# Two transformer layers with latent, sliding-window, delta-rule and cross attention

A Trainium2 kernel in raw Bass, and a series of changes to it. Each change is traced through the code, then its result is given.

The kernel places its tiles at fixed byte offsets in SBUF, so tiles of different phases share bytes. Each engine has a `Queue`; `do` appends an instruction, returns, when it is given a signal, a token made of a semaphore name and its count, and turns the tokens it is given into `wait_ge` entries ahead of the instruction, unless its queue has already waited for that count. `gemm` multiplies operands split into high and low parts on TensorE, into two pairs of PSUM banks, and calls an evacuation function for each finished chunk. Norms, rope, bias, softmax, convolution and delta-rule steps are generators in `bg`, which `pump()` advances between matmul groups and which take the other four PSUM banks from `Banks`. The engines are ordered only by these tokens, and a generator's tokens exist only once its step has been emitted.

## The inputs

The reference program's inputs, by name, type and shape:

~~~text
x: float32 [1, 256, 2048]
positions: int32 [1, 256]
rel_bias: float32 [32, 16]
attn_norm: float32 [1, 2048]
w_in: float32 [1, 2048, 2368]
q_a_norm: float32 [1, 512]
w_q_b: float32 [1, 512, 1536]
kv_a_norm: float32 [1, 512]
w_kv_b: float32 [1, 512, 2048]
sinks: float32 [1, 16]
w_out: float32 [1, 2048, 2048]
mlp_norm: float32 [1, 2048]
w_up: float32 [1, 2048, 8192]
w_down: float32 [1, 8192, 2048]
final_norm: float32 [2048]
mem_2: float32 [1, 256, 2048]
norm_mix_g_2: float32 [1, 2048]
w_in_2: float32 [1, 2048, 6160]
dn_conv_w_2: float32 [1, 4, 3072]
dn_a_log_2: float32 [1, 8]
dn_dt_bias_2: float32 [1, 8]
dn_norm_g_2: float32 [1, 128]
cf_dw_w_2: float32 [1, 31, 1024]
cf_dw_b_2: float32 [1, 1024]
cf_ln_g_2: float32 [1, 1024]
cf_ln_b_2: float32 [1, 1024]
w_out_2: float32 [1, 2048, 2048]
norm_xa_g_2: float32 [1, 2048]
norm_mem_g_2: float32 [1, 2048]
xa_wq_2: float32 [1, 2048, 2048]
xa_wk_2: float32 [1, 2048, 2048]
xa_wv_2: float32 [1, 2048, 2048]
xa_wo_2: float32 [1, 2048, 2048]
norm_mlp_g_2: float32 [1, 2048]
mlp_w1_2: float32 [1, 2048, 8192]
mlp_w2_2: float32 [1, 8192, 2048]
norm_final_g_2: float32 [2048]
~~~

## The kernel

This version passes the check below. Parts that the changes do not touch are left out, as marked.

~~~python
from contextlib import ExitStack
import numpy as np
import concourse.bass as bass
from concourse import mybir
P = 128
F32 = mybir.dt.float32
F32R = mybir.dt.float32r
BF16 = mybir.dt.bfloat16
I32 = mybir.dt.int32
ALU = mybir.AluOpType
ACT = mybir.ActivationFunctionType
AX = mybir.AxisListType.X
ADD, SUB, MUL, MAX, MIN = ALU.add, ALU.subtract, ALU.mult, ALU.max, ALU.min
NEG = -1.0e30
EPS = 1e-6
LOW = -87.0
D = 2048
KT = D // P
TWO_PI = 2.0 * np.pi
C1 = 6.28125
C2 = float(np.float32(np.round((TWO_PI - C1) * 2.0**22) / 2.0**22))
C3 = float(TWO_PI - C1 - C2)
MAGIC = 1.5 * 2.0**23
NW = 3
NR = 4
LEVELS = (1, 2, 4, 8, 16, 32, 64)
CONST_COLS = {}
# ... lines 28 to 54 left out
class Queue:
    def __init__(self, prog, name):
        self.prog, self.name, self.ops, self.seen = prog, name, [], {}
    def do(self, fn, waits=(), sig=None, inc=1):
        for w in flat(waits):
            name, value = w
            if self.seen.get(name, 0) < value:
                self.seen[name] = value
                self.ops.append((None, name, value))
        tok = None
        if sig is not None:
            assert self.prog.owner.setdefault(sig, self.name) == self.name
            self.prog.count[sig] = self.prog.count.get(sig, 0) + inc
            tok = (sig, self.prog.count[sig])
        self.ops.append((fn, sig, inc))
        return tok
# ... lines 71 to 78 left out
class Prog:
# ... lines 80 to 83 left out
    def run(self, ctx):
        nc = self.nc
        sems = {n: ctx.enter_context(nc.semaphore(n)) for n in self.count}
        block = ctx.enter_context(nc.Block())
        def body(q):
            def emit(eng):
                for fn, sig, val in q.ops:
                    if fn is None:
                        eng.wait_ge(sems[sig], val)
                    elif sig is None:
                        fn(eng)
                    else:
                        fn(eng).then_inc(sems[sig], val)
            return emit
        block.sync(body(self.sync))
        block.gpsimd(body(self.pool))
        block.scalar(body(self.act))
        block.vector(body(self.dve))
        block.tensor(body(self.pe))
class Stage:
    def __init__(self, p, name):
        self.p, self.name = p, name
    def act(self, out, in_, func, *w, **kw):
        return self.p.act.do(lambda e: e.activation(out, in_, func, **kw), w, self.name + "_a")
    def tt(self, out, a, b, op, *w):
        return self.p.dve.do(lambda e: e.tensor_tensor(out, a, b, op), w, self.name + "_v")
    def ptt(self, out, a, b, op, *w):
        return self.p.pool.do(lambda e: e.tensor_tensor(out, a, b, op), w, self.name + "_g")
    def ts(self, out, a, s1, op0, *w, s2=None, op1=None):
        if op1 is None:
            return self.p.dve.do(lambda e: e.tensor_scalar(out, a, s1, None, op0), w, self.name + "_v")
        return self.p.dve.do(lambda e: e.tensor_scalar(out, a, s1, s2, op0, op1), w, self.name + "_v")
    def stt(self, out, a, s, b, op0, op1, *w, accum_out=None):
        return self.p.dve.do(lambda e: e.scalar_tensor_tensor(out, a, s, b, op0, op1, accum_out=accum_out),
                             w, self.name + "_v")
    def red(self, out, a, op, *w):
        return self.p.dve.do(lambda e: e.tensor_reduce(out, a, AX, op), w, self.name + "_v")
    def copy(self, out, a, *w):
        return self.p.dve.do(lambda e: e.tensor_copy(out, a), w, self.name + "_v")
    def pred(self, out, mask, data, *w):
        return self.p.dve.do(lambda e: e.copy_predicated(out, mask, data), w, self.name + "_v")
    def recip(self, out, a, *w):
        return self.p.dve.do(lambda e: e.reciprocal(out, a), w, self.name + "_v")
    def vset(self, out, c, *w):
        return self.p.dve.do(lambda e: e.memset(out, c), w, self.name + "_v")
# ... lines 129 to 133 left out
class Banks:
    def __init__(self, aps):
        self.aps, self.ready = aps, [(i, []) for i in range(len(aps))]
    def get(self):
        i, toks = self.ready.pop(0)
        return i, self.aps[i], toks
    def free(self, i, *toks):
        self.ready.append((i, list(toks)))
def rr(*gens):
    gens = list(gens)
    while gens:
        for g in list(gens):
            if next(g, "end") == "end":
                gens.remove(g)
        yield
def chain(*gens):
    for g in gens:
        yield from g
def drain(g):
    for _ in g:
        pass
def build(nc, A, out):
    p = Prog(nc)
    base = -(-nc.sbuf_base // 64) * 64
    at = [base]
    def place(name, shape, dt, offset=None):
        n = int(np.prod(shape[1:])) * (2 if dt == BF16 else 4)
# ... lines 161 to 166 left out
    WH, _ = place("WH", [P, NR, 1024], F32R)
    WL, _ = place("WL", [P, NR, 1024], F32R)
# ... lines 169 to 172 left out
    CST, _ = place("CST", [P, ncc], F32)
    COL1, _ = place("COL1", [P, 128], F32)
    COL2, _ = place("COL2", [P, 3], F32)
    DNW, _ = place("DNW", [P, 96], F32)
    CFW, _ = place("CFW", [P, 248], F32)
    IDB, _ = place("IDB", [P, P], BF16)
    RBB, _ = place("RBB", [P, 3, 64], BF16)
    SINK, _ = place("SINK", [P, 16], F32)
    ALOG, _ = place("ALOG", [P, 16], F32)
    CS, _ = place("CS", [P, 2, 2, 32], F32)
    SM, _ = place("SM", [P, 576], F32)
    JK, _ = place("JK", [P, 512], F32)
    ar0 = at[0]
    sm_at = [0]
    def small(n):
        a = SM[:, sm_at[0]:sm_at[0] + n]
        sm_at[0] += n
        assert sm_at[0] <= 576
        return a
    def arena(name, shape, off, dt=F32):
        return place(name, shape, dt, ar0 + off)[0]
    def inht(name, shape, off, dt=F32):
        return place(name, shape, dt, ht0 + off)[0]
    def inh(name, shape, off, dt=F32):
# ... lines 197 to 202 left out
    ps = [nc.alloc_psum_tensor(f"ps{i}", [P, 512], F32) for i in range(8)]
    G = [[ps[0], ps[1]], [ps[2], ps[3]]]
    banks = Banks([t[:, :] for t in ps[4:]])
    def dma(q, o, i, *w, sig):
        return q.do(lambda e: e.dma_start(o, i), w, sig, 16)
    plan, order = [], []
    def add_gemm(key, W, kts, chunks, segs=None):
        nk = kts[1] - kts[0]
        if segs is None:
            segs = [(ci, 0, nk) for ci in range(len(chunks))]
        seen, full = {}, []
        for ci, ka, kb in segs:
            first = ci not in seen
            seen[ci] = seen.get(ci, 0) + kb - ka
            full.append((ci, ka, kb, first, seen[ci] == nk))
            c0, w = chunks[ci]
            for k0 in range(kts[0] + ka, kts[0] + kb, 4):
                plan.append((W, k0, c0, w))
        order.append((key, chunks, full))
# ... lines 222 to 260 left out
    def gemm(key, X, xtok, evac):
        k, chunks, segs = order[state["gemm"]]
        assert k == key, (k, key)
        state["gemm"] += 1
        gset = {}
        for ci, ka, kb, first, last_seg in segs:
            c0, w = chunks[ci]
            if first:
                gset[ci] = state["gset"]
                state["gset"] ^= 1
            gs = gset[ci]
            tok = None
            for k2 in range(ka, kb, 2):
                i = state["half"]
                split_to(i + NR - 1)
                state["half"] += 1
                for kt in (k2, k2 + 1):
                    while xtok[kt] is None:
                        assert bg
                        pump()
                for kk in range(2):
                    kt = k2 + kk
                    wh, wl = (t[:, i % NR, kk * w:(kk + 1) * w] for t in (WH, WL))
                    start, stop = first and kt == ka, last_seg and kt == kb - 1
                    for tb in range(2):
                        o = G[gs][tb][:, 0:w]
                        xh, xl = X(0, kt)[:, tb * P:(tb + 1) * P], X(1, kt)[:, tb * P:(tb + 1) * P]
                        ready = (split_tok[i], xtok[kt], gfree[gs][tb] if start else None)
                        last = kk == 1 and tb == 1
                        st_g.mm(o, xh, wh, ready, start=start, stop=False, sig=False)
                        st_g.mm(o, xh, wl, start=False, stop=False, sig=False)
                        tok = st_g.mm(o, xl, wh, start=False, stop=stop, sig=last)
                pe_free[i] = tok
                pump()
            if last_seg:
                gfree[gs] = evac(ci, c0, w, [G[gs][tb][:, 0:w] for tb in range(2)], tok)
        return tok
    def cols(a, b):
        return [(c, min(512, b - c)) for c in range(a, b, 512)]
    up_chunks = [[(e * 1024, 512), (e * 1024 + 512, 512)] for e in range(8)]
    add_gemm("w_in", A["w_in"], (0, KT), [(1024, 512), (1536, 512), (2048, 320), (0, 512), (512, 512)])
    QKV = ["q0", "q1", "kv0", "kv1", "q2", "kv2", "kv3"]
    for key in QKV:
        c = 512 * int(key[-1])
        add_gemm(key, A["w_q_b" if key[0] == "q" else "w_kv_b"], (0, 4), [(c, 512)])
    add_gemm("w_out", A["w_out"], (0, KT), cols(0, D),
             [(0, 8, 16), (1, 8, 16), (0, 0, 8), (1, 0, 8), (2, 0, 16), (3, 0, 16)])
    def plan_mlp(tag, up, down):
# ... lines 309 to 325 left out
    x_v = A["x"].rearrange("a (b p) n -> p (a b) n", p=P)
    q = p.sync
    GR = arena("GR", [112, P], 60416)
    GR2 = arena("GR2", [P, 3, P], 60928)
    PI = arena("PI", [P, 2 + 256], 62464, I32)
    RBF = arena("RBF", [P, 64], 63552)
    RB1 = arena("RB1", [P, 2, 64], 63808)
    PR = arena("PR", [2, P], 64320, I32)
    GR3 = arena("GR3", [3, P], 64832)
    GRA = arena("GRA", [16, P], 65344)
    PF = inht("PF", [P, 2 + 256], 29824)
    st0 = Stage(p, "prep")
    t_c = dma(q, CST[:, 0:c1], A["consts"][:, 0:c1], sig="ld_const")
    t_a = dma(q, GRA[:, :], A["attn_norm"].rearrange("(k p) -> k p", p=P), sig="ld_gain0")
    t_x = []
    def load_x(c):
        t_x.append(dma(q, H[:, :, c * 512:(c + 1) * 512], x_v[:, :, c * 512:(c + 1) * 512], sig=f"ld_x{c}"))
    load_x(0)
    load(0)
# ... lines 345 to 422 left out
    def newton(st, r, x, t, scale, *w):
        a = st.ts(x, x, scale, MUL, w, s2=EPS, op1=ADD)
        b = st.stt(t, r, -0.5, r, MUL, MUL, w)
        b = st.tt(t, t, x, MUL, a, b)
        return st.stt(r, t, 1.5, r, ADD, MUL, b)
    jk = [None]
    def rsqrt_of(st, rs, ss, lv, scale, *w):
        a = st.act(lv, ss, ACT.Ln, w, t_c, scale=scale, bias=cst("eps"))
        a = st.act(rs, lv, ACT.Exp, a, scale=-0.5)
        return newton(st, rs, ss, lv, scale, a)
    def square_sum(st, src, dst, *w):
        jk[0] = st.act(JK[:, 0:src.shape[-1]], src, ACT.Square, w, jk[0], accum_out=dst)
        return jk[0]
    class Norm:
        def __init__(self, name, src, kts, gain, dst, done, row_gain=None, squared=False):
# ... lines 438 to 441 left out
            self.sq, self.seen, self.tok = [], 0, None
        def chunk(self, c, toks, dfree=None):
            st, src = self.st, [self.src(tb, c) for tb in range(2)]
            while not gains(self.gain):
                yield
            t_gain = gains(self.gain)
            if self.row_gain is not None:
                row, t_row = self.row_gain
                for tb in range(2):
                    a = square_sum(st, src[tb], self.sums[1][:, tb, c:c + 1], toks[tb])
                    self.sq.append(a)
                    toks[tb] = st.tt(src[tb], src[tb], row[:, c * 512:(c + 1) * 512], MUL, toks[tb], a, t_row)
            for pr in range(2):
                bi, bk, bf = banks.get()
                for q in range(2):
                    for tb in range(2):
                        o = (2 * pr + q) * P
                        t = st.tr(bk[:, q * 256 + tb * P:q * 256 + (tb + 1) * P], src[tb][:, o:o + P], ident, toks[tb],
                                  bf, t_c, sig=(q == 1 and tb == 1))
                k0 = 4 * c + 2 * pr
                for kt in (k0, k0 + 1):
                    h = st.act(self.dst(0, kt), bk[:, (kt - k0) * 256:(kt - k0 + 1) * 256], ACT.Copy, t, dfree, t_gain,
                               scale=g1(self.gain, kt))
                for kt in (k0, k0 + 1):
                    self.done[kt] = st.stt(self.dst(1, kt), bk[:, (kt - k0) * 256:(kt - k0 + 1) * 256],
                                           g1(self.gain, kt), self.dst(0, kt).bitcast(F32), MUL, SUB, h, dfree, t_gain)
                banks.free(bi, self.done[k0 + 1], h)
                if pr == 0:
                    yield
            for tb in range(2):
                self.sq.append(square_sum(st, src[tb], self.sums[0][:, tb, c:c + 1], toks[tb]))
            self.seen += 1
            if self.seen == self.n:
                yield
                self.tok = self.scale()
            yield
# ... lines 478 to 513 left out
    PC = arena("PC", [P, 2, 1024], 8192 - 8192)
    PS = arena("PS", [P, 2, 1344], 8192)
    BIAS = arena("BIAS", [P, 16, 2, P], 18944)
    CT = arena("CT", [P, 2, 8, 256], 35328, F32R)
    KD = arena("KD", [P, 2, 2, 2, 64], 51712)
    KRT = arena("KRT", [P, 256], 53760)
    RT = arena("RT", [P, 4, 256], 54784)
    TMP = arena("TMP", [P, 2, P], 58880)
    CC = inht("CC", [P, 64, 33], 16384, BF16)
    OH = inht("OH", [P, 64, 32], 20608, BF16)
    OHT = inht("OHT", [P, 2, 1024], 24704, BF16)
    ND = inht("ND", [P, 2, P], 28800)
    stb = Stage(p, "bias")
    t_bias = [None]
    def gen_angles():
        st = Stage(p, "rope0")
        ang, n, nh, nl, r, c = (RT[:, i // 2, (i % 2) * 128:(i % 2) * 128 + 64].rearrange("p (b k) -> p b k", b=2)
                                for i in range(6))
        for tb in range(2):
            a = st.ts(ang[:, tb, :], cst("inv"), PF[:, tb:tb + 1], MUL, t_pf, t_c, t_c2)
        a = st.ts(n, ang, float(1.0 / TWO_PI), MUL, a, s2=MAGIC, op1=ADD)
        a = st.ts(n, n, MAGIC, SUB, a)
        a = st.ts(nh, n, 1.0 / 4096.0, MUL, a, s2=MAGIC, op1=ADD)
        a = st.ts(nh, nh, MAGIC, SUB, a, s2=4096.0, op1=MUL)
        a = st.tt(nl, n, nh, SUB, a)
        yield
        src = ang
        for cc in (C1, C2, C3):
            for part in (nh, nl):
                a = st.stt(r, part, -cc, src, MUL, ADD, a)
                src = r
        a = st.ts(r, r, 3.1415925, MIN, a, s2=-3.1415925, op1=MAX)
        b = st.ts(c, r, float(np.pi / 2), ADD, a)
        d = st.ts(ang, c, float(np.pi), ALU.is_gt, b, s2=-float(TWO_PI), op1=MUL)
        d = st.tt(c, c, ang, ADD, d)
        d = st.ts(c, c, 3.1415925, MIN, d, s2=-3.1415925, op1=MAX)
        st.act(CS[:, 1, :, :], r, ACT.Sin, a)
        t_cs[0] = st.act(CS[:, 0, :, :], c, ACT.Sin, d)
        p.act.do(lambda e: e.preload_act_table_set("natural_log_exp_and_others"))
        yield
    t_cs = [None]
    def gen_bias():
        yield from gen_angles()
        st = stb
        a = st.ts(ND[:, 0, :], PF[:, 2:130], -1.0, MUL, t_pf, s2=PF[:, 0:1], op1=ADD)
        b = st.ts(ND[:, 1, :], PF[:, 2:130], -1.0, MUL, s2=PF[:, 1:2], op1=ADD)
        c = st.ts(TMP[:, 0, :], PF[:, 130:258], -1.0, MUL, s2=PF[:, 1:2], op1=ADD)
        b = st.pred(ND[:, 1, :], cst("ge").bitcast(I32), TMP[:, 0, :], b, c, t_c2)
        a = st.ts(ND[:, :, :], ND[:, :, :], 0.0, MAX, a, b)
# ... lines 563 to 566 left out
        def above(k, *w):
            blk, hf = todo[k]
            nd = ND[:, blk, hf * 64:hf * 64 + 64].unsqueeze(2).to_broadcast([P, 64, 33])
            thr = cst("bounds").unsqueeze(1).to_broadcast([P, 64, 33])
            return st.tt(CC[:, :, :], nd, thr, ALU.is_ge, a, w)
        def onehot(c, free):
            return st.tt(OH[:, :, :], CC[:, :, 0:32], CC[:, :, 1:33], SUB, c, free)
        c = above(0)
        yield
        o = onehot(c, None)
        yield
        for k, (blk, hf) in enumerate(todo):
            ev = []
            for g2 in range(2):
                bi, bk, bf = banks.get()
                bb = bk.bitcast(BF16)
                for g in range(8):
                    k0 = (g2 * 8 + g) * 4
                    t = st.tr(bb[:, g * P:(g + 1) * P], OH[:, k0:k0 + 4, :].rearrange("p k j -> p (k j)"),
                              IDB[:, :], o, bf, t_idb, sig=(g == 7))
                e = st.act(OHT[:, g2, :], bb, ACT.Copy, t, oht_free)
                ev.append(e)
                banks.free(bi, e)
# ... lines 590 to 615 left out
    def ev_win(ci, c0, w, acc, tok):
        st = Stage(p, "evwin")
        res = []
        ci = (ci + 2) % 5
        for tb in range(2):
            dst = PC[:, tb, c0:c0 + w] if ci < 2 else PS[:, tb, c0 - 1024:c0 - 1024 + w]
            pre = n_in.ready()
            e = (st.act(dst, acc[tb], ACT.Copy, tok, pre, scale=n_in.rs[:, 0:1]) if tb == 0
                 else st.ts(dst, acc[tb], n_in.rs[:, 1:2], MUL, tok, pre))
            res.append(e)
            tok_p[(ci, tb)] = e
        if ci in (0, 1):
            bg.insert(0, n_c[ci].chunk(0, list(res)))
        return res
    tok_c = [[None] * 4, [None] * 4]
    n_c = [Norm(f"ln_c{ci}", lambda tb, c, o=512 * ci: PC[:, tb, o:o + 512], 4, nm,
                lambda part, kt, o=4 * ci: CT[:, part, o + kt, :], tok_c[ci])
           for ci, nm in enumerate(("q_a_norm", "kv_a_norm"))]
    Q = inht("Q", [P, 2, 1536], 0)
    KV = inht("KV", [P, 2, 2048], 12288)
    st2 = Stage(p, "rope")
    st3 = Stage(p, "swa")
    QST = inh("QST", [P, 8, 256], 0)
    KTD = inh("KTD", [P, 2, 256], 8192)
    PTS2 = [[inh(f"PTS0{i}", [P, 2, 3, P], 10240 + 3072 * i) for i in range(2)],
            [arena("PTS10", [P, 2, 3, P], 68096), inht("PTS11", [P, 2, 3, P], 28672)]]
    S = arena("S", [P, 2, 2, 4, P], 59904)
    t_win = [None]
# ... lines 644 to 694 left out
    def swa_heads(par, t_q, t_k):
# ... lines 696 to 698 left out
        PTS = PTS2[par]
# ... lines 700 to 705 left out
        for hg in (par, par + 2):
            g = hg // 2
            ready = []
            for i in range(4):
# ... lines 710 to 722 left out
                if i % 2:
                    yield
            sk = SINK[:, 4 * hg:4 * hg + 4].unsqueeze(1).to_broadcast([P, 2, 4])
            m3 = mx.rearrange("p (b h) -> p b h", b=2)
            a = st.red(mx, v, MAX, ready)
# ... lines 728 to 734 left out
                e1.append(st.act(v[:, i, :], v[:, i, :], ACT.Exp, b, bias=mx[:, i:i + 1], accum_out=sm_[:, i:i + 1]))
                if i % 4 == 3:
                    yield
            d = st.tt(sm_, sm_, es, ADD, e1, e2)
            d = st.recip(rd, sm_, d)
            n = st.tt(v, v, rd.unsqueeze(2).to_broadcast([P, 8, P]), MUL, d)
            yield
            ev = []
            for tb in range(2):
                bi, bk, bf = banks.get()
                for i in range(4):
                    t = st.tr(bk[:, i * P:(i + 1) * P], sb[:, tb, i, :], ident, n, bf, sig=(i == 3))
                for i in range(2):
# ... lines 748 to 750 left out
                    else:
                        for j, mk in ((1, "gt"), (2, "le")):
                            ev.append(st.tt(PTS[i][:, :, j, :], bv, cst(mk).unsqueeze(1).to_broadcast([P, 2, P]), MUL, t,
                                            pt_free, spare))
                banks.free(bi, ev)
# ... lines 756 to 782 left out
    def ev_tok(key):
        st = Stage(p, "ev" + key)
        c, isq = int(key[-1]), key[0] == "q"
        dst, norm = (Q, n_c[0]) if isq else (KV, n_c[1])
        def evac(ci, c0, w, acc, tok):
            res = []
            while not isq and t_bias[0] is None:
# ... lines 790 to 804 left out
    SC = float((128 + 64) ** -0.5)
    a0 = CONST_COLS["zero"][0]
    begun = [False] * 8
    def gen_mla(h):
        st = Stage(p, f"mla{h % 6}")
        u = h % 6
        B = HB[u]
# ... lines 812 to 877 left out
    def ev_h(name, norm=None, scaled=None):
        st = Stage(p, name)
        def evac(ci, c0, w, acc, tok):
            res = []
            for tb in range(2):
                d = H[:, tb, c0:c0 + w]
                if scaled is None:
                    res.append(st.tt(d, d, acc[tb], ADD, tok, t_hx))
                else:
                    res.append(st.stt(d, d, scaled.r1[:, tb:tb + 1], acc[tb], MUL, ADD, tok, scaled.tok))
            if norm is not None:
                bg.append(norm.chunk(ci, list(res)))
            return res
        return evac
# ... lines 892 to 896 left out
    def mlp(tag, norm, X, HB_, ev_last):
        U = arena(f"U{tag}", [P, 3, 2, 512], 16384)
        U2 = arena(f"V{tag}", [P, 3, 2, 512], 28672)
        tok_hid = [[None] * 8, [None] * 8]
        hid_free = [None, None]
        u_free = [None] * 3
        st = Stage(p, f"hid{tag}")
        n = [0]
        def hid(part, b, kt):
            return HB_[:, part, 8 * b + kt, :]
        def turn(u, e, ci, toks, free):
            b = e % 2
            for pr in range(2):
                bi, bk, bf = banks.get()
                for i in range(2):
                    for tb in range(2):
                        c = (2 * pr + i) * P
                        t = st.tr(bk[:, i * 256 + tb * P:i * 256 + (tb + 1) * P], U2[:, u, tb, c:c + P], ident, toks,
                                  bf, sig=(i == 1 and tb == 1))
                kt = 4 * ci + 2 * pr
                hi, lo = (HB_[:, part, 8 * b + kt:8 * b + kt + 2, :].rearrange("p a t -> p (a t)") for part in range(2))
                tk = split2(st, hi, lo, bk, t, free)
                banks.free(bi, tk)
                tok_hid[b][kt] = tok_hid[b][kt + 1] = tk
                u_free[u] = t
                yield
        def ev_up(e):
            free = hid_free[e % 2]
            tok_hid[e % 2][:] = [None] * 8
            def evac(ci, c0, w, acc, tok):
                u = n[0] % 3
                n[0] += 1
                toks, res = [], []
                for tb in range(2):
                    r = st.act(U[:, u, tb, :], acc[tb], ACT.Relu, tok, u_free[u], norm.ready(),
                               scale=norm.r1[:, tb:tb + 1])
                    s = st.stt(U2[:, u, tb, :], acc[tb], 0.0, U[:, u, tb, :], MAX, MUL, r, u_free[u])
                    toks.append(s)
                    res.append(s)
                bg.append(turn(u, e, ci, toks, free))
                return res
            return evac
        gemm(f"{tag}u0", X, norm.done, ev_up(0))
        ev_d = ev_h(f"evd{tag}")
        for e in range(8):
            if e < 7:
                t_up = gemm(f"{tag}u{e + 1}", X, norm.done, ev_up(e + 1))
            hid_free[e % 2] = gemm(f"{tag}d{e}", lambda part, kt: hid(part, e % 2, kt), tok_hid[e % 2],
                                   ev_d if e < 7 else ev_last)
        return t_up, hid_free[1]
    MEM = arena("MEM", [P, 2, D], 40960)
    FN = arena("FN", [P, D], 0)
# ... lines 949 to 957 left out
    GA = arena("GA", [P, 2, 1024], 0)
    CP = arena("CP", [P, 8, 286], 8256)
    GE = arena("GE", [P, 2, 512], 17408)
    AC = arena("AC", [P, 8, 256], 21504)
    QB = arena("QB", [P, 2, 512], 0)
    QC = arena("QC", [P, 4, 259], 4096)
    QA = [arena("QA0", [P, 4, 256], 17408), arena("QA1", [P, 4, 256], 59392)]
    QE = [arena("QE0", [P, 4, 256], 29696), arena("QE1", [P, 4, 256], 54272)]
    QE2 = arena("QE2", [P, 2, 512], 29696)
    PRD = [arena(f"PRD{i}", [P, 4, 256], 63488 + 4096 * i) for i in range(2)]
    KTn = arena("KTn", [P, 8, 256], 33792)
    QTn = arena("QTn", [P, 8, 256], 41984)
    VT = arena("VT", [P, 2, 8, P], 50176)
    ZZ = arena("ZZ", [P, 2, 1024], 0)
    Z = [ZZ[:, :, 512 * i:512 * i + 512] for i in range(2)]
    XS = [inht(f"XS{i}", [P, 8, P], (i // 4) * 16384 + (i % 4) * 4096) for i in range(8)]
    E0 = arena("E0", [P, 8, P], 17408)
    LNA = arena("LNA", [P, 8, 256], 8256)
    LNR = arena("LNR", [P, 256], 58368)
    KVS = arena("KVS", [P, 2, 512], 29696)
    BA = small(32).rearrange("p (b c) -> p b c", b=2)
# ... lines 979 to 981 left out
    tok_k, tok_qn, tok_v = [None, None], [None, None], [None, None]
    t_zz, t_ba = [], []
    qa_free, qe_free = [None, None], [None, None]
    tok_z = [[t_zz, qa_free], [t_zz, qa_free]]
    t_ga, t_cp = {}, [None] * 8
    free = {"ge": None, "qe2": None, "qb": None, "qc": None, "qa": qa_free, "qe": qe_free}
    pace = [3]
    def gate(ci, c):
        e = t_mx[ci]
        a = yield from sigm_steps(stm, QE2[:, :, :], GE[:, :, :], e, free["qe2"])
        yield
        o = GA[:, :, c * 512:(c + 1) * 512]
        g = stm.tt(o, o, QE2[:, :, :], MUL, a, t_ga[(c, 0)], t_ga[(c, 1)])
        free["ge"] = free["qe2"] = g
        yield
        for pr in range(2):
            bi, bk, bf = banks.get()
            for i in range(2):
                for tb in range(2):
                    o = c * 512 + (2 * pr + i) * P
                    t = stm.tr(bk[:, i * 256 + tb * P:i * 256 + (tb + 1) * P], GA[:, tb, o:o + P], ident, bf, g,
                               sig=(i == 1 and tb == 1))
            ct = 4 * c + 2 * pr
            a = stm.act(CP[:, ct:ct + 2, 30:286], bk.rearrange("p (c t) -> p c t", c=2), ACT.Copy, t, t_pad)
            banks.free(bi, a)
            t_cp[ct] = t_cp[ct + 1] = a
        free["qb"] = free["qc"] = t
        yield
    def conv31():
# ... lines 1011 to 1020 left out
        for j in range(1, 31):
            for g in range(2):
# ... lines 1023 to 1029 left out
                yield
                for _ in range(pace[0]):
                    yield
        add(*left)
        yield
    def g_at(name):
        return gcol[name]
    def qkv(kind, c, e, n):
        st = stq
        u, v = (0, 1, 0, 1, 0, 1)[n], (0, 1, 0, 1, 0, 0)[n]
        A_, E_ = QA[u], QE[v]
        for pr in range(2):
            bi, bk, bf = banks.get()
            for i in range(2):
                for tb in range(2):
                    o = (2 * pr + i) * P
                    t = st.tr(bk[:, i * 256 + tb * P:i * 256 + (tb + 1) * P], QB[:, tb, o:o + P], ident, bf, e,
                              sig=(i == 1 and tb == 1))
            a = st.act(QC[:, 2 * pr:2 * pr + 2, 3:259], bk.rearrange("p (c t) -> p c t", c=2), ACT.Copy, t,
                       free["qc"], t_pad2)
# ... lines 1050 to 1053 left out
        for j in range(4):
            for i in range(4):
# ... lines 1056 to 1058 left out
                else:
                    tk[i] = st.stt(A_[:, i, :], QC[:, i, j:j + 256], w, A_[:, i, :], MUL, ADD, tk[i])
            yield
        free["qc"] = tk[3]
        qa, qe = (t[:, :, :].rearrange("p c t -> p (c t)") for t in (A_, E_))
        a = yield from sigm_steps(st, qe, qa, tk, qe_free[v], free["qe2"], memx)
        yield
        a = st.tt(qa, qa, qe, MUL, a)
        yield
        if kind == "v":
            for tb in range(2):
                bi, bk, bf = banks.get()
                for i in range(4):
                    t = st.tr(bk[:, i * P:(i + 1) * P], A_[:, i, tb * P:(tb + 1) * P], ident, bf, a, sig=(i == 3))
                w = st.act(VT[:, tb, 4 * c:4 * c + 4, :].rearrange("p h d -> p (h d)"), bk, ACT.Copy, t, memx, qe_free)
                banks.free(bi, w)
            tok_v[c] = w
# ... lines 1076 to 1099 left out
    def ev_mix(ci, c0, w, acc, tok):
# ... lines 1101 to 1107 left out
        for tb in range(2):
# ... lines 1109 to 1115 left out
            else:
                z0 = c0 - 3072
                wz = min(w, 1024 - z0)
                r = put(tb, ZZ[:, tb, z0:z0 + wz], acc[tb][:, 0:wz], tok, free["qb"], free["qc"])
                t_zz.append(r)
                if wz < w:
                    r = put(tb, BA[:, tb, :], acc[tb][:, wz:w], tok)
                    t_ba.append(r)
            res.append(r)
        t_mx[ci] = res
        if ci == 2:
            bg.append(gate(2, 0))
        if ci == 3:
            bg.append(chain(gate(3, 1), start_conv()))
        if ci == 9:
            pace[0] = 0
        if ci == 10:
            bg.append(gates())
        if ci in qkv_at:
            bg.append(qkv(*qkv_at[ci], res, ci - 4))
        return res
    def memx_all():
        n_mem.ready()
        return memx, n_mem.tok
    def start_conv():
        t = stm.vset(QC[:, :, 0:3], 0.0, free["qc"])
        t_pad2[0] = t
        bg.append(chain(conv31(), gen_ln()))
        yield
    kx, vx = (nc.dram_tensor(n, [2 * P, D], F32).ap().rearrange("(b p) n -> p b n", p=P) for n in ("kx", "vx"))
# ... lines 1146 to 1178 left out
    def gen_ln():
# ... lines 1180 to 1182 left out
        for c in range(8):
            t = st.mm(bk[:, 0:256], cst("mean"), AC[:, c, :], t_conv[c], bf, start=(c == 0), stop=(c == 7))
        a = st.tt(AC[:, :, :], AC[:, :, :], bk[:, 0:256].unsqueeze(1).to_broadcast([P, 8, 256]), SUB, t)
        banks.free(bi, a)
        yield
        b = st.act(fl(LNA), fl(AC), ACT.Square, a)
        yield
        bi, bk, bf = banks.get()
        for c in range(8):
            t = st.mm(bk[:, 0:256], cst("mean"), LNA[:, c, :], b, bf, start=(c == 0), stop=(c == 7))
        a = st.ts(LNA[:, 0, :], bk[:, 0:256], 1.0, MUL, t, s2=EPS, op1=ADD)
        banks.free(bi, a)
        yield
        b = st.act(LNR[:, :], LNA[:, 0, :], ACT.Ln, a)
        b = st.act(LNR[:, :], LNR[:, :], ACT.Exp, b, scale=-0.5)
        yield
        a = st.stt(LNA[:, 1, :], LNR[:, :], -0.5, LNR[:, :], MUL, MUL, b)
        a = st.tt(LNA[:, 1, :], LNA[:, 1, :], LNA[:, 0, :], MUL, a)
        a = st.stt(LNR[:, :], LNA[:, 1, :], 1.5, LNR[:, :], ADD, MUL, a)
        a = st.tt(LNA[:, :, :], AC[:, :, :], LNR[:, :].unsqueeze(1).to_broadcast([P, 8, 256]), MUL, a, t)
        yield
        b = []
        for c in range(8):
            g, bb = (COL1[:, gcol[n] + c:gcol[n] + c + 1] for n in ("cf_ln_g_2", "cf_ln_b_2"))
            b.append(st.ts(AC[:, c, :], LNA[:, c, :], g, MUL, a, s2=bb, op1=ADD))
        yield
        ev = []
        for c in range(2):
            e = yield from sigm_steps(st, LNA[:, 4 * c:4 * c + 4, :], AC[:, 4 * c:4 * c + 4, :], b)
            ev.append(e)
        yield
        for c in range(2):
            cs = slice(4 * c, 4 * c + 4)
            ev[c] = st.tt(LNA[:, cs, :], AC[:, cs, :], LNA[:, cs, :], MUL, ev[c])
        while t_xs[1] is None:
            yield
        hl = []
        for c in range(2):
            hl.append(st.act(HT[:, 0, 8 + 4 * c:12 + 4 * c, :], LNA[:, 4 * c:4 * c + 4, :], ACT.Copy, ev[c], t_xs))
        yield
        for c in range(2):
            a = st.tt(HT[:, 1, 8 + 4 * c:12 + 4 * c, :], LNA[:, 4 * c:4 * c + 4, :],
                      HT[:, 0, 8 + 4 * c:12 + 4 * c, :].bitcast(F32), SUB, hl[c], t_xs)
            for k in range(4):
# ... lines 1227 to 1229 left out
    def gen_delta():
# ... lines 1231 to 1233 left out
        PP, KB = E0, [KB0, KB1]
# ... lines 1235 to 1245 left out
        for b in range(2):
# ... lines 1247 to 1249 left out
            for hb in range(2):
                bi, bk, bf = banks.get()
                t = st.mm(bk, cst("ones"), M[:, 4 * hb:4 * hb + 4, :].rearrange("p h c -> p (h c)"), a, bf)
                ev.append(st.tt(DT[:, 4 * hb:4 * hb + 4, :], h3(bk), bc(gc[:, b, 4 * hb:4 * hb + 4], 4), SUB, t, prev))
                banks.free(bi, ev[-1])
            yield
# ... lines 1256 to 1261 left out
            for hb in range(2):
                bi, bk, bf = banks.get()
                t = st.mm(bk, cst("ones"), M[:, 4 * hb:4 * hb + 4, :].rearrange("p h c -> p (h c)"), a, bf)
                ev.append(st.tt(AT[:, 4 * hb:4 * hb + 4, :], h3(bk), DT[:, 4 * hb:4 * hb + 4, :], MUL, t, t_dt, prev))
                banks.free(bi, ev[-1])
            yield
            t_at, t_qk, t_kb = [], [], []
            for hb in range(2):
                hs = slice(4 * hb, 4 * hb + 4)
                bi, bk, bf = banks.get()
                for i in range(4):
                    k = KTn[:, 4 * hb + i, lo:hi]
                    t = st.mm(bk[:, i * P:(i + 1) * P], k, k, tok_k, bf, sig=(i == 3))
                t_at.append(st.tt(AT[:, hs, :], AT[:, hs, :], h3(bk), MUL, t, ev))
# ... lines 1276 to 1401 left out
            if b == 1:
                yield
                for hb, bi, bk, ts in t_s:
# ... lines 1405 to 1409 left out
                    banks.free(bi, r)
            prev = [t, t_o_]
            bg.append(gen_o(b, list(t_o_), p_free))
    o_red, t_xs = [None, None], [None, None]
    def gen_o(b, toks, p_free):
        st = Stage(p, f"out{b}")
        ss, lv, rs = small(8), small(8), small(8)
        sq = E0
        yield
        a = st.act(sq[:, :, :], VT[:, b, :, :], ACT.Square, toks, p_free)
        yield
        o_red[b] = a = st.red(ss, sq[:, :, :], ADD, a)
        yield
        a = st.act(lv, ss, ACT.Ln, a, scale=1.0 / P, bias=cst("eps"))
        r = st.act(rs, lv, ACT.Exp, a, scale=-0.5)
        yield
        a = newton(st, rs, ss, lv, 1.0 / P, r)
        a = st.tt(VT[:, b, :, :], VT[:, b, :, :], rs.unsqueeze(2).to_broadcast([P, 8, P]), MUL, a)
        for i in range(2):
            while t_zs[(i, b)] is None:
                yield
            hs = slice(4 * i, 4 * i + 4)
            v = VT[:, b, hs, :].rearrange("p h c -> p (h c)")
            a = st.tt(v, v, Z[i][:, b, :], MUL, a, t_zs[(i, b)])
        o_tok[b] = a
# ... lines 1435 to 1438 left out
        for pr in range(4):
            bi, bk, bf = banks.get()
            for i in range(2):
                for tb in range(2):
                    t = st.tr(bk[:, i * 256 + tb * P:i * 256 + (tb + 1) * P], VT[:, tb, 2 * pr + i, :], ident, bf, o_tok,
                              sig=(i == 1 and tb == 1))
            hi_, lo_ = (HT[:, q, 2 * pr:2 * pr + 2, :].rearrange("p c t -> p (c t)") for q in range(2))
            h = st.act(hi_, bk, ACT.Copy, t, t_xs, scale=COL2[:, 2:3])
            a = st.stt(lo_, bk, COL2[:, 2:3], hi_.bitcast(F32), MUL, SUB, h, t_xs)
            tok_m[2 * pr] = tok_m[2 * pr + 1] = a
            banks.free(bi, a)
            yield
    t_zs = {(i, b): None for i in range(2) for b in range(2)}
    ZT = arena("ZT", [P, 2, 512], 59392)
    def sigm_steps(st, o, x, *w):
        t = st.act(o, x, ACT.Abs, *w)
        t = st.act(o, o, ACT.Exp, t, scale=-1.0)
        t = st.act(o, o, ACT.Ln, t, bias=cst("ones")[:, 0:1])
        yield
        t = st.stt(o, x, 0.0, o, MIN, SUB, t)
        yield
        return st.act(o, o, ACT.Exp, t)
    def gen_z():
        st = Stage(p, "silu_z")
        prev = None
        for b in range(2):
            for i in range(2):
                a = yield from sigm_steps(st, ZT[:, i, :], Z[i][:, b, :], tok_z[i], t_zs[(i, 0)] if b else None)
                yield
                t_zs[(i, b)] = st.tt(Z[i][:, b, :], Z[i][:, b, :], ZT[:, i, :], MUL, a)
    o_tok = [None, None]
    t_mixg = gemm("mix", ht, mix_x, ev_mix)
    while not t_gt or None in tok_v:
        pump()
    st_kv = Stage(p, "evkvx")
    t_st = [None]
    def ev_spill(dst, name, toks):
        def evac(ci, c0, w, acc, tok):
            res = [st_kv.act(KVS[:, 0, :], acc[0], ACT.Copy, tok, t_st[0], free["qe"], scale=n_mem.rs[:, 0:1]),
                   st_kv.ts(KVS[:, 1, :], acc[1], n_mem.rs[:, 1:2], MUL, tok, t_st[0], free["qe"])]
            t_st[0] = dma(p.sync, dst[:, :, c0:c0 + w], KVS[:, :, :], res, sig=name)
            toks[ci] = t_st[0]
            return res
        return evac
    bg.insert(0, gen_delta())
    bg.append(gen_z())
    t_kx, t_vx = {}, {}
    gemm("xk", xt, memx, ev_spill(kx, "st_kx", t_kx))
    t_xv = gemm("xv", xt, memx, ev_spill(vx, "st_vx", t_vx))
    XV = arena("XV", [P, 2, D], 0)
    XKT = arena("XKT", [P, KT, 256], 16384)
    XKB = arena("XKB", [P, 2, D], 32768)
# ... lines 1491 to 1516 left out
    QX = arena("QX", [P, 2, 2, 512], 32768)
    QXT = arena("QXT", [P, 2, 4, 256], 40960)
    PX = arena("PX", [P, 2, 2, 256], 49152)
    PXT = arena("PXT", [P, 2, 2, 256], 53248)
# ... lines 1521 to 1523 left out
    XSC = float(512.0 ** -0.5)
    def head(h, e):
# ... lines 1526 to 1577 left out
        yield
    def ev_xq(ci, c0, w, acc, tok):
        u = ci % 2
        assert None not in t_xk
        tok = [tok, n_xa.ready(), xkb_free[0]]
        res = [stx.act(QX[:, u, 0, :], acc[0], ACT.Copy, tok, qx_free[u], scale=n_xa.rs[:, 0:1]),
               stx.ts(QX[:, u, 1, :], acc[1], n_xa.rs[:, 1:2], MUL, tok, qx_free[u])]
        bg.append(head(ci, res))
        return res
    gemm("xq", xt, n_xa.done, ev_xq)
    n_m2 = next_norm("lnm2", "norm_mlp_g_2", xt, squared=True)
    t_xo = gemm("xo", ht, tok_yx, ev_h("evxo", n_m2))
    FG = arena("FG", [P, D], 0)
    t_fg = dma(p.sync, FG[:, :], A["norm_final_g_2"].partition_broadcast(P), t_xo, sig="ld_fg")
    o_v = out.rearrange("a (b p) n -> p (a b) n", p=P)
    st_l = Stage(p, "last")
    class Last:
        def __init__(self):
            self.sums, self.sq = small(8).rearrange("p (b c) -> p b c", b=2), []
            self.toks = [[None] * 4, [None] * 4]
        def __call__(self, ci, c0, w, acc, tok):
            res = []
            for tb in range(2):
                d = H[:, tb, c0:c0 + w]
                r = st_l.tt(d, d, acc[tb], ADD, tok)
                a = square_sum(st_l, d, self.sums[:, tb, ci:ci + 1], r)
                self.sq.append(a)
                res.append(r)
            for tb in range(2):
                d = H[:, tb, c0:c0 + w]
                self.toks[tb][ci] = st_l.tt(d, d, FG[:, c0:c0 + w], MUL, self.sq, t_fg)
            return res
    fin = Last()
    mlp("m2", n_m2, xt, HT, fin)
    finish_bg()
    ss, lv, rs = small(2), small(2), small(2)
    a = st_l.red(ss, fin.sums, ADD, fin.sq)
    a = rsqrt_of(st_l, rs, ss, lv, 1.0 / D, a)
    for c in range(4):
        for tb in range(2):
            d = H[:, tb, c * 512:(c + 1) * 512]
            t = fin.toks[tb][c]
            e = (st_l.act(d, d, ACT.Copy, a, t, scale=rs[:, 0:1]) if tb == 0 and c < 2
                 else st_l.ts(d, d, rs[:, tb:tb + 1], MUL, a, t))
            t_out = dma(p.sync, o_v[:, tb, c * 512:(c + 1) * 512], d, e, sig="st_out")
    p.sync.do(lambda e: e.nop(), [t_out])
    assert state["half"] == 2 * len(plan)
    with ExitStack() as ctx:
        p.run(ctx)
NAMES = ["x", "positions", "rel_bias", "attn_norm", "w_in", "q_a_norm", "w_q_b", "kv_a_norm", "w_kv_b", "sinks",
         "w_out", "mlp_norm", "w_up", "w_down", "final_norm", "mem_2", "norm_mix_g_2", "w_in_2", "dn_conv_w_2",
         "dn_a_log_2", "dn_dt_bias_2", "dn_norm_g_2", "cf_dw_w_2", "cf_dw_b_2", "cf_ln_g_2", "cf_ln_b_2", "w_out_2",
         "norm_xa_g_2", "norm_mem_g_2", "xa_wq_2", "xa_wk_2", "xa_wv_2", "xa_wo_2", "norm_mlp_g_2", "mlp_w1_2",
         "mlp_w2_2", "norm_final_g_2"]
LAYERED = {"x", "rel_bias", "final_norm", "mem_2", "norm_final_g_2"}
def kernel(**inputs):
    import concourse.bacc as bacc
    from concourse.bass_utils import run_bass_kernel_spmd
    nc = bacc.Bacc("TRN2", target_bir_lowering=False, num_devices=1, dynamic_dma_scratch_size=1024)
    arrays, aps = {}, {}
# ... lines 1638 to 1643 left out
    for name, a in arrays.items():
        aps[name[3:]] = nc.dram_tensor(name, a.shape, mybir.dt.from_np(a.dtype), kind="ExternalInput").ap()
    out = nc.dram_tensor("out_0", (1, 256, D), F32, kind="ExternalOutput").ap()
# ... lines 1647 to 1650 left out
~~~

## The check

Each version is built for the chip and then run in the instruction-level simulator with its race detector on. The run must end, and the outputs must be finite and agree with the reference within bounds. A version can fail by a data race (a PSUM bank conflict among them), a semaphore race, a deadlock, NaN or inf, wrong values, a read of memory that it has not written, or a refusal by the build. The simulator fills memory that was never written with NaN and refuses most reads of bytes that still belong to an earlier tile.

## Change 1, to the kernel above

~~~diff
--- before.py
+++ after.py
@@ -149,9 +149,8 @@
 def chain(*gens):
     for g in gens:
         yield from g
-def drain(g):
-    for _ in g:
-        pass
+def one_step():
+    yield
 def build(nc, A, out):
     p = Prog(nc)
     base = -(-nc.sbuf_base // 64) * 64
@@ -299,7 +298,7 @@
         return [(c, min(512, b - c)) for c in range(a, b, 512)]
     up_chunks = [[(e * 1024, 512), (e * 1024 + 512, 512)] for e in range(8)]
     add_gemm("w_in", A["w_in"], (0, KT), [(1024, 512), (1536, 512), (2048, 320), (0, 512), (512, 512)])
-    QKV = ["q0", "q1", "kv0", "kv1", "q2", "kv2", "kv3"]
+    QKV = ["q0", "q1", "q2", "kv0", "kv1", "kv2", "kv3"]
     for key in QKV:
         c = 512 * int(key[-1])
         add_gemm(key, A["w_q_b" if key[0] == "q" else "w_kv_b"], (0, 4), [(c, 512)])
@@ -329,6 +328,7 @@
     GR2 = arena("GR2", [P, 3, P], 60928)
     PI = arena("PI", [P, 2 + 256], 62464, I32)
     RBF = arena("RBF", [P, 64], 63552)
+    RBP = inht("RBP", [P, 64], 30976)
     RB1 = arena("RB1", [P, 2, 64], 63808)
     PR = arena("PR", [2, P], 64320, I32)
     GR3 = arena("GR3", [3, P], 64832)
~~~

The change replaces the helper `drain` with `one_step`, moves "q2" ahead of the "kv" entries in `QKV`, and declares a tile `RBP` over the HT buffer. Two things are to be checked: whether every reader of `Q` and `KV` still waits for the columns it uses under the new `QKV` order, and whether `RBP` shares no bytes with a tile that is live beside it.

`ev_tok` takes its chunk from the name: `c, isq = int(key[-1]), key[0] == "q"`. So "q2" fills the same columns of `Q` wherever it stands in the list. A head has 1536 / 8 = 192 columns of `Q` and 2048 / 8 = 256 of `KV`. Chunk kv0 completes heads 0 and 1, kv1 heads 2 and 3, and so on, and these pairs need `Q` up to columns 384, 768, 1152 and 1536. With all q chunks first, the last producer of every pair is still its own kv chunk. The guard `while not isq and t_bias[0] is None:` passes over q chunks, but `Q` ends at byte 12288 of the HT buffer and `CC` starts at 16384. `KV`, 12288 to 28672, does meet the bias tiles and keeps the guard.

`RBP` spans 30976 to 31232. `PF` ends at 29824 + 258 * 4 = 30856 and `ND` at 29824. `PTS11`, 28672 to 31744, covers it, but no instruction names `RBP`, so no byte is touched. No printed line calls `drain` or `one_step` either.

Verdict: it passes the check.

Result: the version passed the check.

## Change 2, on top of change 1

~~~diff
--- before.py
+++ after.py
@@ -298,7 +298,7 @@
         return [(c, min(512, b - c)) for c in range(a, b, 512)]
     up_chunks = [[(e * 1024, 512), (e * 1024 + 512, 512)] for e in range(8)]
     add_gemm("w_in", A["w_in"], (0, KT), [(1024, 512), (1536, 512), (2048, 320), (0, 512), (512, 512)])
-    QKV = ["q0", "q1", "q2", "kv0", "kv1", "kv2", "kv3"]
+    QKV = ["q0", "q1", "kv0", "kv1", "q2", "kv2", "kv3"]
     for key in QKV:
         c = 512 * int(key[-1])
         add_gemm(key, A["w_q_b" if key[0] == "q" else "w_kv_b"], (0, 4), [(c, 512)])
@@ -328,7 +328,6 @@
     GR2 = arena("GR2", [P, 3, P], 60928)
     PI = arena("PI", [P, 2 + 256], 62464, I32)
     RBF = arena("RBF", [P, 64], 63552)
-    RBP = inht("RBP", [P, 64], 30976)
     RB1 = arena("RB1", [P, 2, 64], 63808)
     PR = arena("PR", [2, P], 64320, I32)
     GR3 = arena("GR3", [3, P], 64832)
@@ -553,7 +552,6 @@
         yield
     t_cs = [None]
     def gen_bias():
-        yield from gen_angles()
         st = stb
         a = st.ts(ND[:, 0, :], PF[:, 2:130], -1.0, MUL, t_pf, s2=PF[:, 0:1], op1=ADD)
         b = st.ts(ND[:, 1, :], PF[:, 2:130], -1.0, MUL, s2=PF[:, 1:2], op1=ADD)
~~~

The change restores the earlier `QKV` order, deletes the tile `RBP`, and removes the call of `gen_angles` from `gen_bias`. Two things are to be checked: whether `CS` is written and `t_cs[0]` set before any rope step reads them, and whether every reader of `Q` and `KV` waits for its columns under the restored `QKV` order.

`CS` is placed without an offset, so its 2 * 2 * 32 = 128 words per partition are not shared with an arena tile. Its printed writers are `st.act(CS[:, 1, :, :], r, ACT.Sin, a)` and `t_cs[0] = st.act(CS[:, 0, :, :], c, ACT.Sin, d)`, both in `gen_angles`. That function is a generator, and its only printed call is the `yield from gen_angles()` that the diff deletes. A generator that nothing iterates emits no instruction, so `CS` has no writer, and `t_cs = [None]` is never replaced. `None` in a wait list means no wait, as in `gfree[gs][tb] if start else None`. A rope step that takes `t_cs[0]` as a wait therefore goes ahead and reads words that hold only the simulator's NaN fill. A chip would rotate by leftover bytes, so the fault is real there too.

The `QKV` order holds: heads 0 to 3 need `Q` up to column 768, which q0 and q1 supply, and "q2" stands before kv2 and kv3, which complete heads 4 to 7. The rope read of `CS` decides.

Verdict: it reads memory that it has not written, or goes out of bounds.

Result: the version read memory that it had not written, or went out of bounds.

~~~text
RuntimeError: Attempt to read data for sbuf tensor CS_64 (id: 21) accessed memory that's uninitialized
~~~

## Change 3, on top of change 1

~~~diff
--- before.py
+++ after.py
@@ -298,7 +298,7 @@
         return [(c, min(512, b - c)) for c in range(a, b, 512)]
     up_chunks = [[(e * 1024, 512), (e * 1024 + 512, 512)] for e in range(8)]
     add_gemm("w_in", A["w_in"], (0, KT), [(1024, 512), (1536, 512), (2048, 320), (0, 512), (512, 512)])
-    QKV = ["q0", "q1", "q2", "kv0", "kv1", "kv2", "kv3"]
+    QKV = ["q0", "q1", "kv0", "kv1", "q2", "kv2", "kv3"]
     for key in QKV:
         c = 512 * int(key[-1])
         add_gemm(key, A["w_q_b" if key[0] == "q" else "w_kv_b"], (0, 4), [(c, 512)])
@@ -328,7 +328,6 @@
     GR2 = arena("GR2", [P, 3, P], 60928)
     PI = arena("PI", [P, 2 + 256], 62464, I32)
     RBF = arena("RBF", [P, 64], 63552)
-    RBP = inht("RBP", [P, 64], 30976)
     RB1 = arena("RB1", [P, 2, 64], 63808)
     PR = arena("PR", [2, P], 64320, I32)
     GR3 = arena("GR3", [3, P], 64832)
@@ -553,7 +552,6 @@
         yield
     t_cs = [None]
     def gen_bias():
-        yield from gen_angles()
         st = stb
         a = st.ts(ND[:, 0, :], PF[:, 2:130], -1.0, MUL, t_pf, s2=PF[:, 0:1], op1=ADD)
         b = st.ts(ND[:, 1, :], PF[:, 2:130], -1.0, MUL, s2=PF[:, 1:2], op1=ADD)
@@ -738,6 +736,7 @@
             d = st.tt(sm_, sm_, es, ADD, e1, e2)
             d = st.recip(rd, sm_, d)
             n = st.tt(v, v, rd.unsqueeze(2).to_broadcast([P, 8, P]), MUL, d)
+            yield
             yield
             ev = []
             for tb in range(2):
@@ -985,7 +984,7 @@
     tok_z = [[t_zz, qa_free], [t_zz, qa_free]]
     t_ga, t_cp = {}, [None] * 8
     free = {"ge": None, "qe2": None, "qb": None, "qc": None, "qa": qa_free, "qe": qe_free}
-    pace = [3]
+    pace = [2]
     def gate(ci, c):
         e = t_mx[ci]
         a = yield from sigm_steps(stm, QE2[:, :, :], GE[:, :, :], e, free["qe2"])
@@ -1038,6 +1037,7 @@
         st = stq
         u, v = (0, 1, 0, 1, 0, 1)[n], (0, 1, 0, 1, 0, 0)[n]
         A_, E_ = QA[u], QE[v]
+        yield
         for pr in range(2):
             bi, bk, bf = banks.get()
             for i in range(2):
@@ -1066,6 +1066,7 @@
         a = st.tt(qa, qa, qe, MUL, a)
         yield
         if kind == "v":
+            yield
             for tb in range(2):
                 bi, bk, bf = banks.get()
                 for i in range(4):
@@ -1128,7 +1129,7 @@
         if ci == 3:
             bg.append(chain(gate(3, 1), start_conv()))
         if ci == 9:
-            pace[0] = 0
+            pace[0] = 1
         if ci == 10:
             bg.append(gates())
         if ci in qkv_at:
@@ -1198,14 +1199,18 @@
         yield
         a = st.stt(LNA[:, 1, :], LNR[:, :], -0.5, LNR[:, :], MUL, MUL, b)
         a = st.tt(LNA[:, 1, :], LNA[:, 1, :], LNA[:, 0, :], MUL, a)
-        a = st.stt(LNR[:, :], LNA[:, 1, :], 1.5, LNR[:, :], ADD, MUL, a)
-        a = st.tt(LNA[:, :, :], AC[:, :, :], LNR[:, :].unsqueeze(1).to_broadcast([P, 8, 256]), MUL, a, t)
-        yield
-        b = []
+        r = st.stt(LNR[:, :], LNA[:, 1, :], 1.5, LNR[:, :], ADD, MUL, a)
+        yield
+        m, b = [], []
+        for g4 in range(2):
+            cs = slice(4 * g4, 4 * g4 + 4)
+            m.append(st.tt(LNA[:, cs, :], AC[:, cs, :], LNR[:, :].unsqueeze(1).to_broadcast([P, 4, 256]), MUL, r, t))
+            yield
         for c in range(8):
             g, bb = (COL1[:, gcol[n] + c:gcol[n] + c + 1] for n in ("cf_ln_g_2", "cf_ln_b_2"))
-            b.append(st.ts(AC[:, c, :], LNA[:, c, :], g, MUL, a, s2=bb, op1=ADD))
-        yield
+            b.append(st.ts(AC[:, c, :], LNA[:, c, :], g, MUL, m, s2=bb, op1=ADD))
+            if c % 4 == 3:
+                yield
         ev = []
         for c in range(2):
             e = yield from sigm_steps(st, LNA[:, 4 * c:4 * c + 4, :], AC[:, 4 * c:4 * c + 4, :], b)
@@ -1214,6 +1219,7 @@
         for c in range(2):
             cs = slice(4 * c, 4 * c + 4)
             ev[c] = st.tt(LNA[:, cs, :], AC[:, cs, :], LNA[:, cs, :], MUL, ev[c])
+            yield
         while t_xs[1] is None:
             yield
         hl = []
@@ -1266,6 +1272,7 @@
                 banks.free(bi, ev[-1])
             yield
             t_at, t_qk, t_kb = [], [], []
+            pace[0] = 0
             for hb in range(2):
                 hs = slice(4 * hb, 4 * hb + 4)
                 bi, bk, bf = banks.get()
@@ -1466,6 +1473,7 @@
                 a = yield from sigm_steps(st, ZT[:, i, :], Z[i][:, b, :], tok_z[i], t_zs[(i, 0)] if b else None)
                 yield
                 t_zs[(i, b)] = st.tt(Z[i][:, b, :], Z[i][:, b, :], ZT[:, i, :], MUL, a)
+                yield
     o_tok = [None, None]
     t_mixg = gemm("mix", ht, mix_x, ev_mix)
     while not t_gt or None in tok_v:
@@ -1589,6 +1597,7 @@
     t_xo = gemm("xo", ht, tok_yx, ev_h("evxo", n_m2))
     FG = arena("FG", [P, D], 0)
     t_fg = dma(p.sync, FG[:, :], A["norm_final_g_2"].partition_broadcast(P), t_xo, sig="ld_fg")
+    FO = arena("FO", [P, 2, D], 40960)
     o_v = out.rearrange("a (b p) n -> p (a b) n", p=P)
     st_l = Stage(p, "last")
     class Last:
@@ -1600,12 +1609,11 @@
             for tb in range(2):
                 d = H[:, tb, c0:c0 + w]
                 r = st_l.tt(d, d, acc[tb], ADD, tok)
-                a = square_sum(st_l, d, self.sums[:, tb, ci:ci + 1], r)
-                self.sq.append(a)
+                self.sq.append(square_sum(st_l, d, self.sums[:, tb, ci:ci + 1], r))
                 res.append(r)
             for tb in range(2):
-                d = H[:, tb, c0:c0 + w]
-                self.toks[tb][ci] = st_l.tt(d, d, FG[:, c0:c0 + w], MUL, self.sq, t_fg)
+                self.toks[tb][ci] = st_l.tt(FO[:, tb, c0:c0 + w], H[:, tb, c0:c0 + w], FG[:, c0:c0 + w], MUL, res,
+                                            t_xo, t_fg)
             return res
     fin = Last()
     mlp("m2", n_m2, xt, HT, fin)
@@ -1613,14 +1621,19 @@
     ss, lv, rs = small(2), small(2), small(2)
     a = st_l.red(ss, fin.sums, ADD, fin.sq)
     a = rsqrt_of(st_l, rs, ss, lv, 1.0 / D, a)
+    t_out = {}
     for c in range(4):
         for tb in range(2):
-            d = H[:, tb, c * 512:(c + 1) * 512]
+            d = FO[:, tb, c * 512:(c + 1) * 512]
             t = fin.toks[tb][c]
-            e = (st_l.act(d, d, ACT.Copy, a, t, scale=rs[:, 0:1]) if tb == 0 and c < 2
+            on_act = tb == 0 and c < 2
+            e = (st_l.act(d, d, ACT.Copy, a, t, scale=rs[:, 0:1]) if on_act
                  else st_l.ts(d, d, rs[:, tb:tb + 1], MUL, a, t))
-            t_out = dma(p.sync, o_v[:, tb, c * 512:(c + 1) * 512], d, e, sig="st_out")
-    p.sync.do(lambda e: e.nop(), [t_out])
+            if tb == 0 and c >= 2:
+                t_out["act"] = dma(p.act, o_v[:, tb, c * 512:(c + 1) * 512], d, e, sig="st_outa")
+            else:
+                t_out["sp"] = dma(p.sync, o_v[:, tb, c * 512:(c + 1) * 512], d, e, sig="st_out")
+    p.sync.do(lambda e: e.nop(), list(t_out.values()))
     assert state["half"] == 2 * len(plan)
     with ExitStack() as ctx:
         p.run(ctx)
~~~

The change restores the `QKV` order, removes `RBP` and the `gen_angles` call, adds yields, alters `pace`, splits the `LNA` scaling, and sends the output through `FO` on two DMA queues. Two things are to be checked: whether `CS` is written and `t_cs[0]` set before any rope step reads them, and whether `t_xo` covers all earlier accesses to the bytes of `FO`.

The cosines and sines in `CS` come from two `ACT.Sin` steps at the end of `gen_angles`, the second of which sets `t_cs[0]`. The one printed line that runs this generator, `yield from gen_angles()` in `gen_bias`, is deleted, and none of the added yields or `pace` lines starts it. So 0 of the 128 words per partition of `CS` are written, `t_cs[0]` stays `None`, and a rope step has no count to wait for. It reads memory that nothing wrote; a chip would use stale bytes as cosines and sines.

`FO` spans 40960 to 40960 + 2 * 2048 * 4 = 57344, just behind the MLP's `U2`, which ends at 28672 + 12288 = 40960. It covers `QXT`, `PX` and `PXT` of the heads. `t_xo` is the last matmul of "xo", whose matmuls wait for `tok_yx`, and the writes to `FO` name `t_xo, t_fg`. The final `nop` waits for six transfers (96) on `st_out` and two (32) on `st_outa`. That place holds, but the rope read in the first layer comes long before it.

Verdict: it reads memory that it has not written, or goes out of bounds.

Result: the version read memory that it had not written, or went out of bounds.

~~~text
RuntimeError: Attempt to read data for sbuf tensor CS_64 (id: 21) accessed memory that's uninitialized
~~~
